# Contraction-split gate/up weight panels for the first and last expert pairs of the MoE loop, with matching SP prefetch and PE consumption

A Trainium2 kernel in raw Bass, reviewed for correctness before it was run.

## The reference

~~~python
import math
import jax, jax.numpy as jnp
from jax import lax
import numpy as np
D_MODEL = 1024
BATCH = 1
SEQ = 256
DEPTH = 2
DEC_BATCH = 8
DEC_SEQ = 4
PAST_LEN = 2048
PAGE_SIZE = 128
N_EVEN = (DEPTH + 1) // 2
N_ODD = DEPTH // 2
H_A = 4
DK_A = D_MODEL // 16
DV_A = D_MODEL // 8
GK_RANK = 16
GATE_NORM = 16.0
GLA_CHUNK = 16
POOL_WINDOWS = (2, 4, 8, 16)
POOL_CH = D_MODEL // 2
POOL_GROUP = POOL_CH // len(POOL_WINDOWS)
POOL_BUF = max(POOL_WINDOWS) - 1
IN_A = 2 * H_A * DK_A + 2 * H_A * DV_A + GK_RANK + POOL_CH
MIX_A = H_A * DV_A + POOL_CH
H_C = 4
DK_C = D_MODEL // H_C
DV_C = 2 * DK_C
RET_CHUNK = 64
IN_C = 2 * H_C * DK_C + 2 * H_C * DV_C
MIX_C = H_C * DV_C
N_EXPERTS = 64
N_GROUPS = 8
TOPK_GROUPS = 4
TOP_K = 8
D_EXPERT = D_MODEL // 4
D_SHARED = D_MODEL // 4
ROUTED_SCALE = 2.5
P_DIM = 256
ALPHA = (2.0 * DEPTH) ** 0.25
BETA = (8.0 * DEPTH) ** -0.25
NORM_EPS = 1e-5
kernel_name = 'gla_pool_retnet_moe_deepnorm_step'
F32 = jnp.float32
def layer_norm(x, g, b):
    xf = x.astype(F32)
    mu = jnp.mean(xf, axis=-1, keepdims=True)
    xc = xf - mu
    var = jnp.mean(xc * xc, axis=-1, keepdims=True)
    return (xc * lax.rsqrt(var + NORM_EPS) * g.astype(F32) + b.astype(F32)).astype(x.dtype)
def rms_norm(x):
    return x * lax.rsqrt(jnp.mean(x * x, axis=-1, keepdims=True) + NORM_EPS)
def chunked_linear_attention(q, k, v, log_a, s0, chunk):
    B, L, H, K = q.shape
    V = v.shape[-1]
    C = math.gcd(L, chunk)
    N = L // C
    def blocks(t):
        return jnp.moveaxis(t.reshape((B, N, C) + t.shape[2:]), 1, 0)
    causal = jnp.tril(jnp.ones((C, C), dtype=bool))
    def step(S, inp):
        qc, kc, vc, ac = inp
        b = jnp.cumsum(ac, axis=1)
        b_last = b[:, -1:]
        q_in = qc * jnp.exp(b)
        k_in = kc * jnp.exp(-b)
        o_inter = jnp.einsum('bchk,bhkv->bchv', q_in, S)
        att = jnp.einsum('bthk,bshk->bhts', q_in, k_in)
        att = jnp.where(causal, att, 0.0)
        o_intra = jnp.einsum('bhts,bshv->bthv', att, vc)
        k_dec = kc * jnp.exp(b_last - b)
        S_new = jnp.exp(b_last[:, 0])[..., None] * S + jnp.einsum('bshk,bshv->bhkv', k_dec, vc)
        return S_new, o_inter + o_intra
    S_fin, o = lax.scan(step, s0.astype(F32), (blocks(q), blocks(k), blocks(v), blocks(log_a)))
    o = jnp.moveaxis(o, 0, 1).reshape(B, L, H, V)
    return o, S_fin.astype(s0.dtype)
def rotate_every_two(x):
    x1 = x[..., 0::2]
    x2 = x[..., 1::2]
    return jnp.stack([-x2, x1], axis=-1).reshape(x.shape)
def rotate_xpos(x, pos):
    inv = 1.0 / jnp.power(10000.0, jnp.linspace(0.0, 1.0, DK_C // 2, dtype=F32))
    inv = jnp.repeat(inv, 2)
    ang = pos[:, None] * inv[None, :]
    sin = jnp.sin(ang)[None, :, None, :]
    cos = jnp.cos(ang)[None, :, None, :]
    return x * cos + rotate_every_two(x) * sin
def mix_even(x, s_gla, s_pool, start, w_in, w_gk2, b_gk, g_norm, w_pool, b_pool, pool_scale, w_out):
    B, L, _ = x.shape
    z = x @ w_in
    o1 = H_A * DK_A
    o2 = 2 * o1
    o3 = o2 + H_A * DV_A
    o4 = o3 + H_A * DV_A
    o5 = o4 + GK_RANK
    q = z[..., :o1].reshape(B, L, H_A, DK_A).astype(F32) * (DK_A ** -0.5)
    k = z[..., o1:o2].reshape(B, L, H_A, DK_A).astype(F32)
    v = z[..., o2:o3].reshape(B, L, H_A, DV_A).astype(F32)
    r = z[..., o3:o4]
    glr = z[..., o4:o5]
    u = z[..., o5:]
    log_a = jax.nn.log_sigmoid((glr @ w_gk2 + b_gk).astype(F32)).reshape(B, L, H_A, DK_A) / GATE_NORM
    o, s_gla_new = chunked_linear_attention(q, k, v, log_a, s_gla, GLA_CHUNK)
    o = rms_norm(o) * g_norm.astype(F32)
    o_a = o.reshape(B, L, H_A * DV_A) * jax.nn.silu(r.astype(F32))
    ext = jnp.concatenate([s_pool.astype(u.dtype), u], axis=1)
    cs = jnp.cumsum(ext.astype(F32), axis=1)
    cs = jnp.concatenate([jnp.zeros((B, 1, POOL_CH), F32), cs], axis=1)
    pos = start + jnp.arange(L, dtype=jnp.int32)
    uf = u.astype(F32)
    outs = []
    for gi, w in enumerate(POOL_WINDOWS):
        lo, hi = gi * POOL_GROUP, (gi + 1) * POOL_GROUP
        win = cs[:, POOL_BUF + 1:, lo:hi] - cs[:, POOL_BUF + 1 - w:POOL_BUF + 1 - w + L, lo:hi]
        cnt = jnp.minimum(pos + 1, w).astype(F32)[None, :, None]
        d = win / cnt - uf[..., lo:hi]
        outs.append(jnp.einsum('blc,cd->bld', d, w_pool[gi].astype(F32)) + b_pool[gi].astype(F32))
    pooled = jnp.concatenate(outs, axis=-1) * pool_scale.astype(F32)
    mixed = jnp.concatenate([o_a, pooled], axis=-1).astype(x.dtype)
    return mixed @ w_out, s_gla_new, ext[:, -POOL_BUF:]
def mix_odd(x, s_ret, start, w_in, w_out):
    B, L, _ = x.shape
    z = x @ w_in
    o1 = H_C * DK_C
    o2 = 2 * o1
    o3 = o2 + MIX_C
    pos = (start + jnp.arange(L, dtype=jnp.int32)).astype(F32)
    q = rotate_xpos(z[..., :o1].reshape(B, L, H_C, DK_C).astype(F32), pos)
    k = rotate_xpos(z[..., o1:o2].reshape(B, L, H_C, DK_C).astype(F32), pos) * (DK_C ** -0.5)
    v = z[..., o2:o3].reshape(B, L, H_C, DV_C).astype(F32)
    g = z[..., o3:]
    log_gamma = jnp.log1p(-jnp.exp2(-5.0 - jnp.arange(H_C, dtype=F32)))
    log_a = jnp.broadcast_to(log_gamma[None, None, :, None], (B, L, H_C, DK_C))
    o, s_new = chunked_linear_attention(q, k, v, log_a, s_ret, RET_CHUNK)
    o = rms_norm(o).reshape(B, L, MIX_C) * jax.nn.silu(g.astype(F32))
    return o.astype(x.dtype) @ w_out, s_new
def moe(x, w_router, router_bias, w_eg, w_eu, w_ed, w_sg, w_su, w_sd):
    B, L, D = x.shape
    xt = x.reshape(B * L, D)
    T = xt.shape[0]
    scores = jax.nn.sigmoid((xt @ w_router).astype(F32))
    sel = scores + router_bias.astype(F32)
    grp = sel.reshape(T, N_GROUPS, N_EXPERTS // N_GROUPS)
    gscore = jnp.sum(lax.top_k(grp, 2)[0], axis=-1)
    _, gidx = lax.top_k(gscore, TOPK_GROUPS)
    gmask = jnp.sum(jax.nn.one_hot(gidx, N_GROUPS, dtype=F32), axis=1)
    emask = jnp.repeat(gmask, N_EXPERTS // N_GROUPS, axis=1)
    masked = jnp.where(emask > 0, sel, -jnp.inf)
    _, eidx = lax.top_k(masked, TOP_K)
    wsel = jnp.take_along_axis(scores, eidx, axis=1)
    wsel = wsel / (jnp.sum(wsel, axis=-1, keepdims=True) + 1e-20) * ROUTED_SCALE
    gates = jnp.sum(jax.nn.one_hot(eidx, N_EXPERTS, dtype=F32) * wsel[..., None], axis=1)
    def expert_step(acc, ew):
        wg, wu, wd, gcol = ew
        h = jax.nn.silu(xt @ wg) * (xt @ wu)
        return acc + gcol[:, None] * (h @ wd).astype(F32), None
    acc, _ = lax.scan(expert_step, jnp.zeros((T, D), F32), (w_eg, w_eu, w_ed, gates.T))
    shared = ((jax.nn.silu(xt @ w_sg) * (xt @ w_su)) @ w_sd).astype(F32)
    return (acc + shared).astype(x.dtype).reshape(B, L, D)
def trunk(x, p, s_gla, s_pool, s_ret, start, W):
    new_gla, new_pool, new_ret = [], [], []
    for i in range(DEPTH):
        j = i // 2
        if i % 2 == 0:
            h, sg, sp = mix_even(x, s_gla[j], s_pool[j], start, W['w_in_a'][j], W['w_gk2'][j],
                                 W['b_gk'][j], W['g_norm_a'][j], W['w_pool'][j], W['b_pool'][j],
                                 W['pool_scale'][j], W['w_out_a'][j])
            new_gla.append(sg)
            new_pool.append(sp)
        else:
            h, sr = mix_odd(x, s_ret[j], start, W['w_in_c'][j], W['w_out_c'][j])
            new_ret.append(sr)
        x = layer_norm(ALPHA * x + h, W['ln1_g'][i], W['ln1_b'][i])
        f = moe(x, W['w_router'][i], W['router_bias'][i], W['w_exp_gate'][i], W['w_exp_up'][i],
                W['w_exp_down'][i], W['w_sh_gate'][i], W['w_sh_up'][i], W['w_sh_down'][i])
        x = layer_norm(ALPHA * x + f, W['ln2_g'][i], W['ln2_b'][i])
        gate = jax.nn.sigmoid((x @ W['w_ple_gate'][i]).astype(F32))
        x = (x.astype(F32) + gate * (p[i] @ W['w_ple_proj'][i]).astype(F32)).astype(x.dtype)
    return x, jnp.stack(new_gla), jnp.stack(new_pool), jnp.stack(new_ret)
def setup_inputs(seed: int = 0) -> dict:
    key = jax.random.key(seed)
    ks = jax.random.split(key, 40)
    def nrm(k, shape, scale):
        return jax.random.normal(k, shape, F32) * scale
    return {
        'x_prompt': nrm(ks[0], (BATCH, SEQ, D_MODEL), 1.0),
        'x_sample': nrm(ks[1], (DEC_BATCH, DEC_SEQ, D_MODEL), 1.0),
        'state_gla': nrm(ks[2], (N_EVEN, DEC_BATCH, H_A, DK_A, DV_A), 1.0),
        'state_pool': nrm(ks[3], (N_EVEN, DEC_BATCH, POOL_BUF, POOL_CH), 1.0),
        'state_ret': nrm(ks[4], (N_ODD, DEC_BATCH, H_C, DK_C, DV_C), 0.5),
        'p_prompt': nrm(ks[5], (DEPTH, BATCH, SEQ, P_DIM), 1.0),
        'p_sample': nrm(ks[6], (DEPTH, DEC_BATCH, DEC_SEQ, P_DIM), 1.0),
        'w_in_a': nrm(ks[7], (N_EVEN, D_MODEL, IN_A), D_MODEL ** -0.5),
        'w_gk2': nrm(ks[8], (N_EVEN, GK_RANK, H_A * DK_A), GK_RANK ** -0.5),
        'b_gk': nrm(ks[9], (N_EVEN, H_A * DK_A), 0.1),
        'g_norm_a': 1.0 + nrm(ks[10], (N_EVEN, DV_A), 0.02),
        'w_pool': nrm(ks[11], (N_EVEN, len(POOL_WINDOWS), POOL_GROUP, POOL_GROUP), POOL_GROUP ** -0.5),
        'b_pool': nrm(ks[12], (N_EVEN, len(POOL_WINDOWS), POOL_GROUP), 0.02),
        'pool_scale': 1.0 + nrm(ks[13], (N_EVEN, POOL_CH), 0.02),
        'w_out_a': nrm(ks[14], (N_EVEN, MIX_A, D_MODEL), BETA * MIX_A ** -0.5),
        'w_in_c': nrm(ks[15], (N_ODD, D_MODEL, IN_C), D_MODEL ** -0.5),
        'w_out_c': nrm(ks[16], (N_ODD, MIX_C, D_MODEL), BETA * MIX_C ** -0.5),
        'ln1_g': 1.0 + nrm(ks[17], (DEPTH, D_MODEL), 0.02),
        'ln1_b': nrm(ks[18], (DEPTH, D_MODEL), 0.02),
        'ln2_g': 1.0 + nrm(ks[19], (DEPTH, D_MODEL), 0.02),
        'ln2_b': nrm(ks[20], (DEPTH, D_MODEL), 0.02),
        'w_router': nrm(ks[21], (DEPTH, D_MODEL, N_EXPERTS), D_MODEL ** -0.5),
        'router_bias': nrm(ks[22], (DEPTH, N_EXPERTS), 0.01),
        'w_exp_gate': nrm(ks[23], (DEPTH, N_EXPERTS, D_MODEL, D_EXPERT), D_MODEL ** -0.5),
        'w_exp_up': nrm(ks[24], (DEPTH, N_EXPERTS, D_MODEL, D_EXPERT), D_MODEL ** -0.5),
        'w_exp_down': nrm(ks[25], (DEPTH, N_EXPERTS, D_EXPERT, D_MODEL), BETA * D_EXPERT ** -0.5),
        'w_sh_gate': nrm(ks[26], (DEPTH, D_MODEL, D_SHARED), D_MODEL ** -0.5),
        'w_sh_up': nrm(ks[27], (DEPTH, D_MODEL, D_SHARED), D_MODEL ** -0.5),
        'w_sh_down': nrm(ks[28], (DEPTH, D_SHARED, D_MODEL), BETA * D_SHARED ** -0.5),
        'w_ple_gate': nrm(ks[29], (DEPTH, D_MODEL, D_MODEL), D_MODEL ** -0.5),
        'w_ple_proj': nrm(ks[30], (DEPTH, P_DIM, D_MODEL), BETA * P_DIM ** -0.5),
    }
def reference(x_prompt, x_sample, state_gla, state_pool, state_ret, p_prompt, p_sample,
              w_in_a, w_gk2, b_gk, g_norm_a, w_pool, b_pool, pool_scale, w_out_a,
              w_in_c, w_out_c, ln1_g, ln1_b, ln2_g, ln2_b,
              w_router, router_bias, w_exp_gate, w_exp_up, w_exp_down,
              w_sh_gate, w_sh_up, w_sh_down, w_ple_gate, w_ple_proj):
    W = dict(w_in_a=w_in_a, w_gk2=w_gk2, b_gk=b_gk, g_norm_a=g_norm_a, w_pool=w_pool,
             b_pool=b_pool, pool_scale=pool_scale, w_out_a=w_out_a, w_in_c=w_in_c,
             w_out_c=w_out_c, ln1_g=ln1_g, ln1_b=ln1_b, ln2_g=ln2_g, ln2_b=ln2_b,
             w_router=w_router, router_bias=router_bias, w_exp_gate=w_exp_gate,
             w_exp_up=w_exp_up, w_exp_down=w_exp_down, w_sh_gate=w_sh_gate,
             w_sh_up=w_sh_up, w_sh_down=w_sh_down, w_ple_gate=w_ple_gate,
             w_ple_proj=w_ple_proj)
    B = x_prompt.shape[0]
    dt = x_prompt.dtype
    z_gla = jnp.zeros((N_EVEN, B, H_A, DK_A, DV_A), dt)
    z_pool = jnp.zeros((N_EVEN, B, POOL_BUF, POOL_CH), dt)
    z_ret = jnp.zeros((N_ODD, B, H_C, DK_C, DV_C), dt)
    y_prompt, gla_p, pool_p, ret_p = trunk(x_prompt, p_prompt, z_gla, z_pool, z_ret, 0, W)
    y_sample, gla_s, pool_s, ret_s = trunk(x_sample, p_sample, state_gla, state_pool, state_ret,
                                           PAST_LEN, W)
    return (y_prompt, y_sample, gla_p, pool_p, ret_p, gla_s, pool_s, ret_s)
_drawn_inputs = setup_inputs
def setup_inputs(seed=0):
    import zlib
    import numpy as np
    out = dict(_drawn_inputs(seed))
    spreads = {}
    factors = {}
    for name, (base, spread) in spreads.items():
        noise = np.random.default_rng([zlib.crc32(name.encode()), seed]).standard_normal(out[name].shape)
        drawn = base * np.exp(spread * noise) if base else spread * noise
        out[name] = __import__('jax').numpy.asarray(drawn.astype(out[name].dtype))
    for name, factor in factors.items():
        out[name] = (out[name] * factor).astype(out[name].dtype)
    return out
~~~

## The kernel before

This version passed the check below.

Parts that the change does not touch are left out, as marked.

~~~python
from contextlib import ExitStack
import numpy as np
import concourse.bass as bass
from concourse import mybir
F32 = mybir.dt.float32
F32R = mybir.dt.float32r
BF16 = mybir.dt.bfloat16
U32 = mybir.dt.uint32
I32 = mybir.dt.int32
ALU = mybir.AluOpType
ACT = mybir.ActivationFunctionType
AX = mybir.AxisListType
P = 128
D = 1024
SEQ = 256
NSEQ = 8
DSEQ = 4
PAST = 2048
TS = NSEQ * DSEQ
T = SEQ + TS
CH = [(0, 128), (128, 128), (256, TS)]
ORD = (0, 2, 1)
ORD1 = ((0, 1, 2), (0, 2, 1))
KC = D // P
DEPTH = 2
H = 4
DKA = 64
DVA = 128
RANK = 16
CA = 16
NCA = SEQ // CA
WINDOWS = (2, 4, 8, 16)
PBUF = 15
DKC = 256
DVC = 512
E = 64
EG = 8
TOPG = 4
TOPK = 8
DE = 256
ROUTED = 2.5
PD = 256
ALPHA = (2.0 * DEPTH) ** 0.25
EPS = 1e-5
BLK = 64
PAIRS = E // 2
HOME = 16
MOE_PANELS = 3 * PAIRS - 3
def pair_at(s, late=False):
    if not isinstance(s, int):
        return s - 1 if late else s
    return s if s < HOME else PAIRS - 1 if s == HOME else s - 1
SLOTS = 6
PW = 4096
FAR = 4096.0
COLS = 6
BIG = 1e30
EP = E + 8
LOOP_USES = {0: 2 * PAIRS, 1: 3 * PAIRS - 3, 2: 2 * PAIRS - 1}
# ... lines 60 to 64 left out
QCOL, KCOL, VCOL, RCOL, GCOL, UCOL = 0, 256, 512, 1024, 1536, 1552
# ... lines 66 to 73 left out
def constants():
    p = np.arange(P)
    common = [np.eye(P), (p[:, None] < p[None, :]) * 1.0,
              np.tile(np.arange(BLK * 5), (P, 1)),
              np.stack([p + o + 1 - (p + o + 1) % 2 for o, _ in CH] + [(p + o + 1) % 2 for o, _ in CH], 1),
              np.tile((np.arange(8)[None, :] < np.arange(8)[:, None]).reshape(-1), (P, 1)),
              np.tile(np.eye(TS), (4, 4)), np.tile(np.eye(E), (2, 1))]
# ... lines 81 to 87 left out
    even = [np.tile(1.0 - first, (P, 1)), causal * 1.0, causal_s * 1.0,
            (p[:, None] // CA == np.arange(8)[None, :]) * 1.0,
            ((p[:, None] // DSEQ) == np.arange(8)[None, :]) * 1.0,
            np.tile(inv.reshape(-1), (P, 1))]
    f = np.float32
    freq = (f(1.0) / np.power(f(10000.0), np.linspace(0.0, 1.0, DKC // 2, dtype=f), dtype=f)).astype(f)
    pos = np.concatenate([np.arange(SEQ), np.tile(PAST + np.arange(DSEQ), NSEQ)]).astype(f)
# ... lines 95 to 104 left out
    own = np.tile(s[None, :] // DSEQ == np.arange(NSEQ)[:, None], (P, 1, 1))
    qg = np.tile(gam[:, None] ** (s[None, :] % DSEQ + 1), (P, 1, 1))
# ... lines 107 to 209 left out
FIXED_BANKS = {("lists", 0): 0, ("lists", 1): 1, ("flag",): 2, ("rows", 0): 1, ("rows", 1): 2,
# ... lines 211 to 215 left out
ODD_GROUPS = ("qkh", "vv", "vstrips", "gg", "ratt", "kT", "kTs", "roT", "roTs", "sn", "sp", "rms", "out1", "oute1")
# ... lines 217 to 251 left out
def trunk(nc, A, O, C):
    GRP = plan_groups()
    PANELS = plan_panels()
# ... lines 255 to 258 left out
    LAST = {}
# ... lines 260 to 268 left out
    with ExitStack() as ctx:
        def sb(name, cols, dt=F32):
            return ctx.enter_context(nc.sbuf_tensor(name, [P, cols], dt))
        names = {}
        def sem(*name):
            key = "_".join(map(str, name))
            if key not in names:
                names[key] = ctx.enter_context(nc.semaphore(key))
            return names[key]
        W = sb("weights", SLOTS * PW)
# ... lines 279 to 281 left out
        CC = sb("const", C[0].shape[1])
        SIDE = sb("side", 2048)
        SMb = sb("small", 544)
        ASZ = 16830
        TOP = ASZ - 2 * PW
        EARLY = 16 * T
        AR = sb("arena", ASZ)
        SPLIT = sb("split", 1024, F32R)
        YLOW = sb("y_low", 1024, F32R)
        TOH = sb("token_rows", 2 * T, F32R)
        STATE = sb("state", 1024)
        PS = ctx.enter_context(nc.psum_tensor("ps", [P, 8, 512], F32))
        xd = nc.dram_tensor("x_rows", (T, D), F32, kind="Internal").ap()
        X = Xb[:, :].rearrange("p (j n) -> p j n", j=3)
        XT = XTb[:, :].rearrange("p (c t) -> p c t", c=KC)
        LN = LNb[:, :].rearrange("p (k n) -> p k n", k=2)
# ... lines 298 to 318 left out
        MTE = a.take(8 * T).rearrange("p (f t) -> p f t", f=8)
        CE = a.take(C[1].shape[1])
# ... lines 321 to 328 left out
        PUO = gate_ops[:, 0:512]
        bgk, gnorm, bpool, pscale = a.take(2), a.take(1), a.take(4), a.take(4)
        wpool = a.take(512)
        LXB = a.take(4 * T)
        LX, LB = (LXB[:, 2 * T * i:2 * T * i + 2 * T].rearrange("p (f t) -> p f t", f=2) for i in range(2))
        keys = a.take(4 * T)
        KDF, KI = (keys[:, 2 * T * i:2 * T * i + 2 * T].rearrange("p (f t) -> p f t", f=2) for i in range(2))
        RSE = [keys[:, 512 * i:512 * i + 512].rearrange("p (h t) -> p h t", h=4) for i in range(2)]
        EB = a.take(2 * T).rearrange("p (f t) -> p f t", f=2)
        QI = a.take(4 * T).rearrange("p (f k t) -> p f k t", f=2, k=2)
        EN = LX
        DD = LXB.rearrange("p (g t) -> p g t", g=4)
        assert a.at <= TOP
        V = a.take(3 * 512).rearrange("p (j n) -> p j n", j=3)
        UE = a.take(4 * (PBUF + SEQ)).rearrange("p (g t) -> p g t", g=4)
        US = a.take(4 * NSEQ * 19).rearrange("p (g b t) -> p g b t", g=4, b=NSEQ)
        PWK = [a.take(272) for _ in range(2)]
        USC = a.take(4 * TS).rearrange("p (g t) -> p g t", g=4)
        spl = a.take(512)
        SS = a.take(2 * 17 * 128).rearrange("p (f i v) -> p f i v", f=2, i=17)
        gs0 = LNb[:, :].rearrange("p (f b v) -> p f b v", f=2, b=8)
        KDM = SIDE[:, :].rearrange("p (i n) -> p i n", i=8)
        gsn = SIDE[:, :].rearrange("p (f b v) -> p f b v", f=2, b=8)
        SQE = XTb[:, 0:4 * T].rearrange("p (h t) -> p h t", h=4)
        AT = XTb[:, 4 * T:8 * T].rearrange("p (h t) -> p h t", h=4)
        a = Cut(AR[:, :], ASZ)
        MT = a.take(16 * T).rearrange("p (f t) -> p f t", f=16)
        CO = a.take(C[2].shape[1])
# ... lines 357 to 364 left out
        RV = [a.take(3 * 512).rearrange("p (j n) -> p j n", j=3) for _ in range(2)]
        RQ = a.take(4 * T).rearrange("p (f t) -> p f t", f=4)
        RT = a.take(2 * T).rearrange("p (f t) -> p f t", f=2)
        KD = a.take(2 * 256).rearrange("p (j n) -> p j n", j=2)
        KDB = [SPLIT[:, 256 * i:256 * i + 256] for i in range(2)]
        V4 = SPLIT[:, 512:1024]
        O4 = a.take(512)
        RSQ = a.take(4 * T).rearrange("p (f t) -> p f t", f=4)
# ... lines 373 to 375 left out
        QM = SIDE[:, 1024:1536].rearrange("p (e b t) -> p e b t", e=2, b=8)
        KS4 = SIDE[:, 1536:1792].rearrange("p (e a t) -> p e a t", e=2, a=4)
        KSC = SIDE[:, 1792:2048]
        ln = Cut(LNb[:, :], 2 * D)
        ROT = ln.take(4 * T).rearrange("p (f t) -> p f t", f=4)
        RAT = ln.take(384 + TS)
        KH = ln.take(256).bitcast(F32R)
        HOME_UP = [AR[:, TOP + PW * k:TOP + PW * k + PW] for k in range(2)]
        PP = AR[:, TOP:TOP + 3 * D].rearrange("p (j n) -> p j n", j=3)
        a = Cut(AR[:, 0:EARLY], EARLY)
        HSf = a.take(2 * T).rearrange("p (f t) -> p f t", f=2)
        PT = a.take(2 * T).rearrange("p (f t) -> p f t", f=2)
        SC, MSK = (a.take(3 * E).rearrange("p (j e) -> p j e", j=3) for _ in range(2))
        shared_home = a.at
        SEL, MK, MR, CUM = (a.take(3 * E).rearrange("p (j e) -> p j e", j=3) for _ in range(4))
        RPART = AR[:, a.at - 9 * E:a.at - 9 * E + T]
        PIN = a.take(3 * PD).rearrange("p (j n) -> p j n", j=3)
        WR = AR[:, EARLY:EARLY + KC * E]
        hid = Cut(AR[:, shared_home:a.at], a.at - shared_home)
        HS = [hid.take(DE) for _ in range(2)]
        HH = [hid.take(DE) for _ in range(2)]
        HT = [hid.take(2 * P).rearrange("p (c t) -> p c t", c=2) for _ in range(2)]
        OHF = WR[:, 0:3 * P].rearrange("p (j a k) -> p j a k", j=3, a=2)
        G8 = a.take(24 * 8).rearrange("p (g k) -> p g k", g=24)
        GS, RK = a.take(24), a.take(24)
        GT8, GE8 = (a.take(192) for _ in range(2))
        T8 = a.take(24).rearrange("p (j k) -> p j k", j=3)
        DEN = a.take(3)
        POS = a.take(3 * EP).rearrange("p (j e) -> p j e", j=3)
        TAB = a.take(3 * E * COLS // 2).bitcast(BF16).rearrange("p (j e k) -> p j e k", j=3, e=E)
        a = Cut(AR[:, EARLY + KC * E:TOP], TOP - EARLY - KC * E)
        OH = [a.take(3 * P // 2).bitcast(BF16).rearrange("p (j a k) -> p j a k", j=3, a=2) for _ in range(2)]
        YF = STATE[:, :]
        SHD = a.take(D)
        META = [a.take(2) for _ in range(2)]
        GI = [a.take(1).bitcast(U32) for _ in range(2)]
        XG = [a.take(D) for _ in range(2)]
        YHI, YLO = SPLIT[:, :], YLOW[:, :]
        TOK = [TOH[:, T * i:T * i + T] for i in range(2)]
        WSD = STATE[:, :], SHD
        HOME_DOWN = SIDE[:, :], LNb[:, :]
        XGT = [XTb[:, D * i:D * i + D].rearrange("p (c t) -> p c t", c=KC) for i in range(2)]
        SG = [SIDE[:, 512 * i:512 * i + 512] for i in range(2)]
        def halves_of(panel):
            return panel[:, 0:2048], panel[:, 2048:4096]
        def wp(num):
            s = num % SLOTS
            return W[:, s * PW:(s + 1) * PW]
# ... lines 424 to 438 left out
        def full(eng, name):
            b, u = GRP[name]
            eng.wait_ge(bank_full[b], u + 1)
        def emptied(eng, name):
            b, u = GRP[name]
            eng.wait_ge(bank_free[b], u + 1)
        def landed(eng, name):
            n = NUM[name]
            eng.wait_ge(slot_full[n % SLOTS], 32 * (n // SLOTS + 1))
        class Steps:
            def __init__(self, eng, s):
# ... lines 450 to 494 left out
        block = ctx.enter_context(nc.Block())
        def tokens(eng, dst, src, s):
            pr, sa = src
            eng.dma_start(dst[:, 0:2, :], pr.rearrange("(j p) n -> p j n", p=P)).then_inc(s, 16)
            eng.dma_start(dst[0:TS, 2, :], sa).then_inc(s, 16)
        def norm_place(l, k):
            return LN[:, 0, :], LN[:, 1, :]
# ... lines 502 to 505 left out
        def _(sp):
            def wait_slot(num):
                if num >= SLOTS:
                    g = LAST[num - SLOTS]
                    if g[0].startswith("moe"):
                        sp.wait_ge(bank_full[g[1]], GRP[(g[0],)][g[1]] + g[2])
                    else:
                        full(sp, g)
            def panel(name, parts):
                num = NUM[name]
                wait_slot(num)
                for dst, src in parts(wp(num)):
                    sp.dma_start(dst, src).then_inc(slot_full[num % SLOTS], 16)
            def split_cols(w, lo):
                s = w.rearrange("(p c) n -> p c n", c=KC)
                return lambda dst: [
                    (dst.rearrange("p (c n) -> p c n", c=KC)[:, 4 * k:4 * k + 4, :],
                     s[:, 4 * k:4 * k + 4, lo:lo + 512]) for k in range(2)]
            def out_rows(w, k0, lo):
                s = w.rearrange("(t p) n -> p t n", p=P)
                return lambda dst: [
                    (dst.rearrange("p (t n) -> p t n", t=8)[:, 4 * k:4 * k + 4, :],
                     s[:, k0 + 4 * k:k0 + 4 * k + 4, lo:lo + 512]) for k in range(2)]
            def two(a0, a1, how):
                return lambda dst: [(how(dst[:, 0:2048]), a0), (how(dst[:, 2048:4096]), a1)]
            def flat(x):
                return x
            sp.dma_start(ident, C[0][:, 0:P]).then_inc(sem("ident_in"), 16)
            for j in ORD:
                o, r = CH[j]
                src = A["x_prompt"][0][o:o + r, :] if j < 2 else A["x_sample"].rearrange("b s d -> (b s) d")
                sp.dma_start(X[0:r, j, :], src).then_inc(sem("x_in", j), 16)
            for l in range(DEPTH):
                if l % 2 == 0:
# ... lines 540 to 575 left out
                panel((f"shgu{l}",), two(rp(A["w_sh_gate"][l]), rp(A["w_sh_up"][l]), flat))
                n0 = NUM[(f"moe{l}",)]
                base = GRP[(f"moe{l}",)]
                def expert_panel(num, e0, k, dst=None, s=None):
                    dst = halves_of(wp(num)) if dst is None else dst
                    s = slot_full[num % SLOTS] if s is None else s
                    if k < 2:
                        halves = [(A["w_exp_gate"], e0 + k), (A["w_exp_up"], e0 + k)]
                    else:
                        halves = [(A["w_exp_down"], e0), (A["w_exp_down"], e0 + 1)]
                    for q, (w, e) in enumerate(halves):
                        if isinstance(e, int):
                            src = w[l, e:e + 1]
                        else:
                            src = w[l, bass.ds(e, 1)]
                        c = KC if k < 2 else 2
                        sp.dma_start(dst[q],
                                     src.rearrange("o (p c) n -> (o p) (c n)", c=c)).then_inc(s, 16)
                for pr in range(2):
                    for k in range(3):
                        if NUM[(f"shgu{l}",)] + 4 == n0 + 3 * pr + k:
                            if l % 2 == 0:
                                full(sp, ("oTs",))
                                sp.wait_ge(sem("even_out"), 16 * (2 + NSEQ + 2 * H))
                            else:
                                sp.wait_ge(sem("headmix", 1), H)
                                states_out(sp)
                            sp.dma_start(WR, A["w_router"][l].rearrange("(p c) n -> p (c n)", c=KC)).then_inc(sem("router_in"), 16)
                            sp.dma_start(rbias, A["router_bias"][l:l + 1, :].broadcast_to([P, E])).then_inc(sem("rbias_in"), 16)
                            for m in range(2):
                                expert_panel(None, E - 2, m, halves_of(HOME_UP[m]), sem("home_in"))
                            sp.wait_ge(phase_end, 4 * (2 * l + 1))
                            tokens(sp, PIN, (A["p_prompt"][l, 0], A["p_sample"][l].rearrange("b s d -> (b s) d")), sem("p_in"))
                            for f in range(2):
                                sp.dma_start(WSD[f], A["w_sh_down"][l, P * f:P * f + P, :]).then_inc(sem("shared_down_in"), 16)
                        if 3 * pr + k == 5:
                            for q in range(2):
                                if q:
                                    sp.wait_ge(sem("x_affine", l, 1), 3)
                                sp.dma_start(HOME_DOWN[q], A["w_exp_down"][l, E - 2 + q].rearrange("(p c) n -> p (c n)", c=2)
                                             ).then_inc(sem("home_in"), 16)
                        wait_slot(n0 + 3 * pr + k)
                        expert_panel(n0 + 3 * pr + k, 2 * pr, k)
                sp.wait_ge(sem("flag_ready"), l + 1)
                go = sp.value_load(flagi[0:1, 0:1], min_val=0, max_val=1)
                def two_pairs(it, late):
                    for u in range(1 if isinstance(it, int) else 2):
                        for k in range(3):
                            if k == 2:
                                sp.wait_ge(bank_full[1], base[1] + 3 * (u - 1 + late) + 6 * it)
                            else:
                                sp.wait_ge(bank_full[0], base[0] + 2 * (u + late) - 3 + 4 * it)
                            expert_panel(n0 + 3 * u + k, 4 * it + 2 * u, k)
                with sp.Fori(1, HOME // 2 + 1) as it:
                    two_pairs(it, 0)
                with sp.Fori(HOME // 2 + 1, PAIRS // 2 - 1) as it:
                    two_pairs(it, 1)
                two_pairs(PAIRS // 2 - 1, 1)
                tp = lambda w: w.rearrange("(f p) n -> p f n", p=P)
                panel((f"proj{l}",), lambda dst: [
                    (dst[:, 1024 * f:1024 * f + 1024], tp(A["w_ple_proj"][l])[:, f, :]) for f in range(2)])
                for n in range(2):
                    panel((f"pg{l}", n), split_cols(A["w_ple_gate"][l], 512 * n))
                for b in range(2):
                    sp.wait_ge(bank_full[b], base[b] + LOOP_USES[b])
                with sp.If(go > 0):
                    sp.sem_inc(sem("ov_y", l), 1)
                    with sp.Fori(0, 4) as m:
                        with sp.Fori(0, PAIRS) as pr:
                            sp.wait_ge(sem("ov_y", l), m * PAIRS + pr + 1)
                            for k in range(3):
                                dst = wp(n0 + MOE_PANELS - 3 + k)
                                for q in range(2):
                                    w = (A["w_exp_gate"], A["w_exp_up"])[q] if k < 2 else A["w_exp_down"]
                                    e = 2 * pr + (k if k < 2 else q)
                                    sp.dma_start(dst[:, 2048 * q:2048 * q + 2048],
                                                 w[l, bass.ds(e, 1)].rearrange("o (p c) n -> (o p) (c n)", c=KC if k < 2 else 2)
                                                 ).then_inc(sem("ov_w", l), 16)
                    sp.wait_ge(sem("ov_y", l), 4 * PAIRS + 1)
                sp.nop()
        def even_pe(pe, st, begin, end, feat, tok):
# ... lines 657 to 667 left out
            landed(pe, ("qk",))
            w = wp(NUM[("qk",)]).rearrange("p (c n) -> p c n", c=KC)
            for f in range(4):
                feat(("qk", f), lambda c: w[:, c, P * f:P * f + P])
            landed(pe, ("v",))
            w1 = wp(NUM[("v",)]).rearrange("p (c n) -> p c n", c=KC)
            for j, (o, r) in enumerate(CH):
                tok(("v", j), lambda c: XT[:, c, o:o + r], lambda c: w1[:, c, :], r, KC)
            nb = NSEQ * PBUF
# ... lines 677 to 701 left out
            landed(pe, ("u",))
            w2 = wp(NUM[("u",)]).rearrange("p (c n) -> p c n", c=KC)
            for f in range(4):
                feat(("u", f), lambda c: w2[:, c, P * f:P * f + P])
# ... lines 706 to 710 left out
            for nm, n in (("puT", PBUF), ("usT", TS)):
                ps = begin((nm,))
                for g in range(4):
                    src = UE[:, g, SEQ:SEQ + PBUF] if nm == "puT" else USC[:, g, :]
                    last = pe.transpose(ps[0:n, P * g:P * g + P], src, ident)
                end(last, (nm,))
            landed(pe, ("r",))
            w3 = wp(NUM[("r",)]).rearrange("p (c n) -> p c n", c=KC)
            for j in range(2):
                for f in range(2 * j, 2 * j + 2):
# ... lines 721 to 769 left out
        def odd_pe(pe, st, begin, end, feat, tok, fold, transpose_x):
            for kind, h, i in odd_schedule():
                V = RV[h % 2]
# ... lines 773 to 875 left out
        def _(pe):
# ... lines 877 to 884 left out
            def end(ins, name):
                b, u = GRP[name]
                ins.then_inc(bank_full[b], 1)
                st.last = (bank_full[b], u + 1)
            def transpose_x(tag, j, ready=None):
# ... lines 890 to 932 left out
            for l in range(DEPTH):
# ... lines 934 to 978 left out
                end(last, (f"router{l}",))
                sg = wp(NUM[(f"shgu{l}",)]).rearrange("p (m c n) -> p m c n", m=2, c=KC)
                def shared(f):
                    feat((f"sh{l}", f), lambda c: sg[:, f // 2, c, P * (f % 2):P * (f % 2) + P])
# ... lines 983 to 989 left out
                ps = begin((f"scores{l}",))
                for j, (o, r) in enumerate(CH):
                    last = pe.matmul(ps[0:r, E * j:E * j + E], RPART[:, o:o + r], fold_halves, start=True, stop=True)
                end(last, (f"scores{l}",))
# ... lines 994 to 998 left out
                ps = begin((f"cum{l}",))
                for j, (o, r) in enumerate(CH):
                    for jj in range(j):
                        pe.matmul(ps[0:r, E * j:E * j + E], ones[:, 0:r], MSK[:, jj, :], start=(jj == 0), stop=False)
# ... lines 1003 to 1007 left out
                base = GRP[(f"moe{l}",)]
                n0 = NUM[(f"moe{l}",)]
                def meta(u, pr, ps):
                    for j, (o, r) in enumerate(CH):
                        tb = TAB[0:r, j].rearrange("p e k -> p (e k)")
                        rhs = tb[:, 12 * pr:12 * pr + 12] if isinstance(pr, int) else tb[:, bass.ds(12 * pr, 12)]
                        last = pe.matmul(ps[:, 0:12], OH[u][0:r, j].rearrange("p a k -> p (a k)"), rhs,
                                         start=(j == 0), stop=(j == 2))
                    return last
                def sums(j, n, u, stop=False):
# ... lines 1018 to 1022 left out
                    for y in (YHI, YLO):
                        last = pe.matmul(bank((f"sum{l}", j, n)), TOK[u][:, P * j:P * j + P], y[:, 512 * n:512 * n + 512],
                                         start=False, stop=stop and y is YLO, skip_group_check=True)
                    return last
                def rows(u, q, ps):
                    for c in range(4):
                        for j, (o, r) in enumerate(CH):
                            xc = X[0:r, j, :].rearrange("p (m c) -> p c m", c=KC)
                            last = pe.matmul(ps[:, c * P:c * P + P], xc[:, 4 * q + c, :],
                                             OHF[0:r, j].rearrange("p a k -> p (a k)"), start=(j == 0), stop=(j == 2))
                    return last
                def turn_rows(u, q, ps):
                    xc = XG[u].rearrange("p (m c) -> p c m", c=KC)
                    for c in range(4):
                        last = pe.transpose(ps[:, c * P:c * P + P], xc[:, 4 * q + c, :], ident)
                    return last
                def gate_up(u, w, ps):
                    for c in range(KC):
                        for s in range(2):
                            rhs = w[s].rearrange("p (m c n) -> p m c n", m=2, c=KC)[:, :, c, :]
                            last = pe.matmul(ps[64 * s:64 * s + 64, :], XGT[u][:, c, 64 * s:64 * s + 64], rhs,
                                             start=(c == 0), stop=(c == KC - 1))
                    return last
                def turn_hidden(u, ps):
                    hc = HH[u].rearrange("p (m c) -> p c m", c=2)
                    for c in range(2):
                        last = pe.transpose(ps[:, c * P:c * P + P], hc[:, c, :], ident)
                    return last
                def down(u, n, w, ps):
                    wd = [x.rearrange("p (c n) -> p c n", c=2) for x in w]
                    for c in range(2):
                        for s in range(2):
                            last = pe.matmul(ps[64 * s:64 * s + 64, :], HT[u][:, c, 64 * s:64 * s + 64],
                                             wd[s][:, c, 512 * n:512 * n + 512], start=(c == 0), stop=(c == 1))
                    return last
                for k in range(2):
                    pe.wait_ge(sem("onehot", l), k + 1)
                    end(meta(k, k, begin((f"lists{l}", k))), (f"lists{l}", k))
                pe.wait_ge(sem("colmax"), l + 1)
                ps = begin((f"flag{l}",))
                end(pe.transpose(ps[0:1, 0:P], colmax, ident), (f"flag{l}",))
                pe.wait_ge(sem("shared_down_in"), 32 * (l + 1))
                for f in range(2):
                    emptied(pe, (f"sh{l}", 2 + f))
                for j, (o, r) in enumerate(CH):
                    for n in range(2 if j < 2 else 1):
                        ps = begin((f"sum{l}", j, n))
# ... lines 1070 to 1081 left out
                for q in range(2):
                    end(turn_rows(0, q, begin((f"rows{l}", q))), (f"rows{l}", q))
                assert next(order) == (f"moe{l}",)
                for q in range(2):
                    emptied(pe, (f"rows{l}", q))
                for b in range(3):
                    pe.wait_ge(bank_free[b], base[b])
                def two_pairs(it, late=False):
                    for u in range(2):
                        v = 1 - u
                        pr = 2 * it + u
                        first = isinstance(it, int) and it == 0 and u == 0
                        tail = isinstance(it, int) and it == PAIRS // 2 - 1
                        last = tail and u == 1
                        home = isinstance(pr, int) and pr == HOME
                        ring = n0 + 3 * (u - 1 if late or isinstance(pr, int) and pr > HOME else u)
                        if home:
                            pe.wait_ge(sem("home_in"), 96 * (l + 1))
                        else:
                            for n in range(ring, ring + 2):
                                pe.wait_ge(slot_full[n % SLOTS], 32 * (n // SLOTS + 1) + 32 * it)
                        pe.wait_ge(bank_free[0], base[0] + uses(0, pr, 0))
                        gate_up(u, HOME_UP if home else [wp(ring), wp(ring + 1)], PS[:, 0, :]).then_inc(bank_full[0], 1)
                        pe.wait_ge(bank_free[1], base[1] + uses(1, pr, 0))
                        if not last:
                            pe.wait_ge(sem("gathered", v), 8 * PAIRS * l + 16 + 16 * (it + u))
                            turn_rows(v, 0, PS[:, 1, :]).then_inc(bank_full[1], 1)
                            pe.wait_ge(bank_free[2], base[2] + uses(2, pr, 0))
                            turn_rows(v, 1, PS[:, 2, :]).then_inc(bank_full[2], 1)
                        if not first:
                            pe.wait_ge(sem("token_onehot", l), pr)
                            pe.wait_ge(sem("y_split", l), pr)
                            for n in range(2):
                                sums(0, n, v)
                        if not tail:
                            pe.wait_ge(sem("onehot", l), pr + 3)
                            pe.wait_ge(bank_free[1], base[1] + uses(1, pr, 1))
                            meta(u, pair_at(pr + 2, late), PS[:, 1, :]).then_inc(bank_full[1], 1)
                        pe.wait_ge(bank_free[0], base[0] + uses(0, pr, 1))
                        pe.wait_ge(bank_free[2], base[2] + uses(2, pr, 0 if last else 1))
                        turn_hidden(u, PS[:, 2, :]).then_inc(bank_full[2], 1)
                        if not first:
                            for n in range(2):
                                sums(1, n, v)
                            sums(2, 0, v)
                        pe.wait_ge(bank_free[2], base[2] + uses(2, pr, 1 if last else 2))
                        if home:
                            wd = HOME_DOWN
                        else:
                            n = ring + 2
                            wd = halves_of(wp(n))
                            pe.wait_ge(slot_full[n % SLOTS], 32 * (n // SLOTS + 1) + 32 * it)
                        down(u, 0, wd, PS[:, 0, :]).then_inc(bank_full[0], 1)
                        pe.wait_ge(bank_free[1], base[1] + uses(1, pr, 0 if last else 1 if tail else 2))
                        down(u, 1, wd, PS[:, 1, :]).then_inc(bank_full[1], 1)
                two_pairs(0)
                with pe.Fori(1, HOME // 2 - 2) as it:
                    two_pairs(it)
                for it in range(HOME // 2 - 2, HOME // 2 + 1):
                    two_pairs(it)
                with pe.Fori(HOME // 2 + 1, PAIRS // 2 - 1) as it:
                    two_pairs(it, True)
                two_pairs(PAIRS // 2 - 1)
                pe.wait_ge(sem("token_onehot", l), PAIRS)
                pe.wait_ge(sem("y_split", l), PAIRS)
# ... lines 1147 to 1153 left out
                end(sums(1, 1, 1, True), (f"sum{l}", 1, 1))
                last_panels = [wp(n0 + MOE_PANELS - 3 + k) for k in range(3)]
                with pe.If(go > 0):
                    with pe.Fori(0, 4) as m:
                        with pe.Fori(0, PAIRS) as pr:
                            s = m * PAIRS + pr
                            pe.wait_ge(sem("ov_onehot", l), s + 1)
# ... lines 1161 to 1165 left out
                            pe.wait_ge(sem("ov_w", l), 96 * s + 96)
                            gate_up(0, last_panels[0:2], PS[:, 0, :]).then_inc(sem("ov_gu", l), 1)
                            pe.wait_ge(sem("ov_hidden", l), s + 1)
                            turn_hidden(0, PS[:, 2, :]).then_inc(sem("ov_hT", l), 1)
# ... lines 1170 to 1181 left out
                landed(pe, (f"proj{l}",))
                proj = wp(NUM[(f"proj{l}",)])[:, 0:2048].rearrange("p (f n) -> p f n", f=2)
                def project(j):
                    o, r = CH[j]
# ... lines 1186 to 1213 left out
        def _(act):
            st = Steps(act, sem("act_steps"))
            def copy(dst, src, **k):
                return act.activation(dst, src, ACT.Copy, **k)
            def x_half(tag, chunks):
# ... lines 1219 to 1248 left out
            for l in range(DEPTH):
# ... lines 1250 to 1410 left out
                go = act.value_load(flagi[0:1, 0:1], min_val=0, max_val=1)
                def two_pairs(it):
                    for u in range(2):
                        pr = 2 * it + u
                        tail = isinstance(it, int) and it > 0
                        last = tail and u == 1
                        act.wait_ge(bank_full[0], base[0] + uses(0, pr, 1))
                        act.activation(HS[u], PS[:, 0, 0:DE], ACT.Silu).then_inc(sem("silu", l), 1)
                        if not last:
                            for q in range(2):
                                act.wait_ge(bank_full[1 + q], base[1 + q] + uses(1 + q, pr, 1))
                                rows(1 - u, q, PS[:, 1 + q, :]).then_inc(bank_free[1 + q], 1)
                        act.wait_ge(bank_full[2], base[2] + uses(2, pr, 1 if last else 2))
                        copy(HT[u], PS[:, 2, 0:256].rearrange("p (c t) -> p c t", c=2)).then_inc(bank_free[2], 1)
                        act.wait_ge(bank_full[0], base[0] + uses(0, pr, 2))
                        copy(YF[:, 0:512], PS[:, 0, :]).then_inc(bank_free[0], 1)
                        act.wait_ge(bank_full[1], base[1] + uses(1, pr, 1 if last else 2 if tail else 3))
                        copy(YF[:, 512:1024], PS[:, 1, :]).then_inc(bank_free[1], 1)
                two_pairs(0)
# ... lines 1430 to 1687 left out
        def experts_dve(dve, st, TT, TSc, STT, l, x_affine, affine, norm):
# ... lines 1689 to 1774 left out
            st.run(dve.tensor_copy(TAB[:, :, :, 2], MR))
            def onehot(u, pr, off, dst=None):
                pos = POS[:, :, 2 * pr:2 * pr + 2] if isinstance(pr, int) else POS[:, :, bass.ds(2 * pr, 2)]
                it_ = iota[:, 0:BLK] if isinstance(off, int) else iota[:, bass.ds(off, BLK)]
# ... lines 1779 to 1812 left out
            go = dve.value_load(flagi[0:1, 0:1], min_val=0, max_val=1)
            def two_pairs(it, late=False):
                for u in range(2):
                    v = 1 - u
                    pr = 2 * it + u
                    tail = isinstance(it, int) and it == PAIRS // 2 - 1
                    last = tail and u == 1
                    dve.wait_ge(bank_full[0], base[0] + uses(0, pr, 1))
                    dve.wait_ge(sem("silu", l), pr + 1)
                    hidden(u).then_inc(bank_free[0], 1)
                    token_onehot(u).then_inc(sem("token_onehot", l), 1)
                    if not tail:
                        dve.wait_ge(bank_full[1], base[1] + uses(1, pr, 2))
                        dve.wait_ge(sem("token_onehot", l), pr + 1)
                        meta(u, PS[:, 1, :]).then_inc(bank_free[1], 1)
                        onehot(v, pair_at(pr + 3, late), 0).then_inc(sem("onehot", l), 1)
                        dve.wait_ge(bank_free[1], base[1] + uses(1, pr, 2))
                        dve.wait_ge(sem("gathered", u), 8 * PAIRS * l + 16 * it + 16)
# ... lines 1831 to 2066 left out
        def experts_pool(pool, st, store, l):
# ... lines 2068 to 2083 left out
            for u in range(2):
                pool.wait_ge(sem("gather_rows"), PAIRS * l + u + 1)
                gather(u, sem("gathered", u))
            def two_pairs(it):
                for u in range(2):
                    pr = 2 * it + u
                    if isinstance(it, int) and u == 0:
                        pool.wait_ge(bank_full[1], base[1])
                        pool.wait_ge(bank_full[2], base[2])
                    else:
                        pool.wait_ge(bank_full[1], base[1] + 3 * pr - 2)
                        pool.wait_ge(bank_full[2], base[2] + 2 * pr - 1)
                    pool.wait_ge(sem("gather_rows"), PAIRS * l + pr + 3)
                    gather(u, sem("gathered", u))
            two_pairs(0)
            with pool.Fori(1, PAIRS // 2 - 1) as it:
                two_pairs(it)
            pool.wait_ge(bank_full[1], base[1] + uses(1, PAIRS - 1, 0))
            norm_rows(pool, l, 2)
            st.last = None
        @block.gpsimd
        def _(pool):
# ... lines 2106 to 2114 left out
            st.last = None
            def store(dst, src, s):
                pool.dma_start(dst, src).then_inc(s, 16)
            for l in range(DEPTH):
                if l % 2 == 0:
# ... lines 2120 to 2132 left out
_INS = ['x_prompt', 'x_sample', 'state_gla', 'state_pool', 'state_ret', 'p_prompt', 'p_sample',
# ... lines 2134 to 2137 left out
_OUTS = [("y_prompt", (1, SEQ, D)), ("y_sample", (NSEQ, DSEQ, D)), ("gla_prompt", (1, 1, H, DKA, DVA)),
# ... lines 2139 to 2141 left out
def kernel(**inputs):
# ... lines 2143 to 2148 left out
    for name in _INS:
        a = _np.ascontiguousarray(inputs[name])
        arrays[f"in_{name}"] = a
        args[name] = nc.dram_tensor(f"in_{name}", a.shape, _mybir.dt.from_np(a.dtype), kind="ExternalInput").ap()
    tables = []
    for i, a in enumerate(constants()):
        arrays[f"table_{i}"] = a
        tables.append(nc.dram_tensor(f"table_{i}", a.shape, F32, kind="ExternalInput").ap())
    outs = {n: nc.dram_tensor(f"out_{n}", s, F32, kind="ExternalOutput").ap() for n, s in _OUTS}
# ... lines 2158 to 2161 left out
~~~

## The change

The first and last expert pairs should start their gate/up matmuls as soon as one weight panel has landed, not two. For those pairs each panel now holds half of the contraction for both experts and both matrices, and `gate_up_halves` waits per panel and accumulates across the two. After the first half of pair 0, PE raises `half_consumed`, so SP can refill that ring slot earlier. The SP loop peels trip 1 to use that signal, and its final trip loads the last streamed pair in the new layout.

~~~diff
--- before.py
+++ after.py
@@ -590,8 +590,14 @@
                             src = w[l, bass.ds(e, 1)]
                         c = KC if k < 2 else 2
                         sp.dma_start(dst[q],
                                      src.rearrange("o (p c) n -> (o p) (c n)", c=c)).then_inc(s, 16)
+                def contraction_panel(num, e0, k):
+                    s = slot_full[num % SLOTS]
+                    dst = wp(num).rearrange("p (s m x) -> p s m x", s=2, m=2)
+                    for m, w in enumerate((A["w_exp_gate"], A["w_exp_up"])):
+                        src = w[l, e0:e0 + 2].rearrange("e (p c) n -> p e (c n)", c=KC)
+                        sp.dma_start(dst[:, :, m, :], src[:, :, 1024 * k:1024 * k + 1024]).then_inc(s, 16)
                 for pr in range(2):
                     for k in range(3):
                         if NUM[(f"shgu{l}",)] + 4 == n0 + 3 * pr + k:
                             if l % 2 == 0:
@@ -614,24 +620,33 @@
                                     sp.wait_ge(sem("x_affine", l, 1), 3)
                                 sp.dma_start(HOME_DOWN[q], A["w_exp_down"][l, E - 2 + q].rearrange("(p c) n -> p (c n)", c=2)
                                              ).then_inc(sem("home_in"), 16)
                         wait_slot(n0 + 3 * pr + k)
-                        expert_panel(n0 + 3 * pr + k, 2 * pr, k)
+                        if pr == 0 and k < 2:
+                            contraction_panel(k + n0, 0, k)
+                        else:
+                            expert_panel(n0 + 3 * pr + k, 2 * pr, k)
                 sp.wait_ge(sem("flag_ready"), l + 1)
                 go = sp.value_load(flagi[0:1, 0:1], min_val=0, max_val=1)
-                def two_pairs(it, late):
-                    for u in range(1 if isinstance(it, int) else 2):
+                def two_pairs(it, late, pairs=2):
+                    for u in range(pairs):
                         for k in range(3):
                             if k == 2:
                                 sp.wait_ge(bank_full[1], base[1] + 3 * (u - 1 + late) + 6 * it)
+                            elif isinstance(it, int) and it == 1 and u + k == 0:
+                                sp.wait_ge(sem("half_consumed"), l + 1)
                             else:
                                 sp.wait_ge(bank_full[0], base[0] + 2 * (u + late) - 3 + 4 * it)
-                            expert_panel(n0 + 3 * u + k, 4 * it + 2 * u, k)
-                with sp.Fori(1, HOME // 2 + 1) as it:
+                            if isinstance(it, int) and it > 1 and k < 2:
+                                contraction_panel(n0 + 6 * it + 3 * (u - 1) + k, 4 * it, k)
+                            else:
+                                expert_panel(n0 + 3 * u + k, 4 * it + 2 * u, k)
+                two_pairs(1, 0, 2)
+                with sp.Fori(2, HOME // 2 + 1) as it:
                     two_pairs(it, 0)
                 with sp.Fori(HOME // 2 + 1, PAIRS // 2 - 1) as it:
                     two_pairs(it, 1)
-                two_pairs(PAIRS // 2 - 1, 1)
+                two_pairs(PAIRS // 2 - 1, 1, 1)
                 tp = lambda w: w.rearrange("(f p) n -> p f n", p=P)
                 panel((f"proj{l}",), lambda dst: [
                     (dst[:, 1024 * f:1024 * f + 1024], tp(A["w_ple_proj"][l])[:, f, :]) for f in range(2)])
                 for n in range(2):
@@ -1042,8 +1057,20 @@
                             rhs = w[s].rearrange("p (m c n) -> p m c n", m=2, c=KC)[:, :, c, :]
                             last = pe.matmul(ps[64 * s:64 * s + 64, :], XGT[u][:, c, 64 * s:64 * s + 64], rhs,
                                              start=(c == 0), stop=(c == KC - 1))
                     return last
+                def gate_up_halves(u, ring, it, ps):
+                    for k in range(2):
+                        n = ring + k
+                        pe.wait_ge(slot_full[n % SLOTS], 32 * (n // SLOTS + 1) + 32 * it)
+                        w = wp(n).rearrange("p (s m c n) -> p s m c n", s=2, m=2, c=4)
+                        for c in range(4):
+                            for s in range(2):
+                                last = pe.matmul(ps[64 * s:64 * s + 64, :], XGT[u][:, 4 * k + c, 64 * s:64 * s + 64],
+                                                 w[:, s, :, c, :], start=(k == 0 and c == 0), stop=(k == 1 and c == 3))
+                        if it == 0 and k == 0:
+                            last.then_inc(sem("half_consumed"), 1)
+                    return last
                 def turn_hidden(u, ps):
                     hc = HH[u].rearrange("p (m c) -> p c m", c=2)
                     for c in range(2):
                         last = pe.transpose(ps[:, c * P:c * P + P], hc[:, c, :], ident)
@@ -1096,13 +1123,16 @@
                         home = isinstance(pr, int) and pr == HOME
                         ring = n0 + 3 * (u - 1 if late or isinstance(pr, int) and pr > HOME else u)
                         if home:
                             pe.wait_ge(sem("home_in"), 96 * (l + 1))
-                        else:
+                        elif not (first or last):
                             for n in range(ring, ring + 2):
                                 pe.wait_ge(slot_full[n % SLOTS], 32 * (n // SLOTS + 1) + 32 * it)
                         pe.wait_ge(bank_free[0], base[0] + uses(0, pr, 0))
-                        gate_up(u, HOME_UP if home else [wp(ring), wp(ring + 1)], PS[:, 0, :]).then_inc(bank_full[0], 1)
+                        if first or last:
+                            gate_up_halves(u, ring, it, PS[:, 0, :]).then_inc(bank_full[0], 1)
+                        else:
+                            gate_up(u, HOME_UP if home else [wp(ring), wp(ring + 1)], PS[:, 0, :]).then_inc(bank_full[0], 1)
                         pe.wait_ge(bank_free[1], base[1] + uses(1, pr, 0))
                         if not last:
                             pe.wait_ge(sem("gathered", v), 8 * PAIRS * l + 16 + 16 * (it + u))
                             turn_rows(v, 0, PS[:, 1, :]).then_inc(bank_full[1], 1)
~~~

## The check

The check is the build for the chip, then a run in the instruction-level simulator with its race detector on. The run must end, and the outputs must be finite and agree with the reference within bounds. The ways it can end:

A. it passes
B. a data race: two accesses to the same memory (SBUF, PSUM or DRAM) that nothing orders, a PSUM bank conflict among them
C. a semaphore race: a wait that different increments can meet, or an increment or clear that is not ordered with a wait and can change what the wait sees
D. deadlock or hang: instructions wait on each other for ever, whether the build finds the cycle, the simulator stops, or the run times out
E. NaN or inf turns up in an output or on the way
F. wrong values: finite, but they differ from the reference by more than the check allows
G. a read of memory that was never written or still holds another tile's data, or an access out of bounds
H. the build refuses the kernel: no space, an operand or instruction that the hardware rules do not allow, or a check of the builder such as low-precision accumulation
I. the chip stops the program with an error

## The review, before the run

Let j be the streamed pair and s the PE step. The ring has six slots, and panel n0+3j+k sits in slot (n0+3j+k) % 6. PAIRS is 32, so j runs 0..30. The last pair, j=30, owns panels n0+90..n0+92. `last_panels = [wp(n0 + MOE_PANELS - 3 + k) ...]` agrees, since MOE_PANELS is 93.

**Final SP trip (least trusted).** `two_pairs(PAIRS // 2 - 1, 1, 1)` runs with it=15, u=0.
- For k<2 it calls `contraction_panel(n0 + 6 * it + 3 * (u - 1) + k, 4 * it, k)`. The number is n0+90-3+k = n0+87+k, which is slot n0+3+k modulo 6.
- For k=2 it still calls `expert_panel(n0 + 3 * u + k, ...)`, slot n0+2, which is correct.
- PE at s=31 has u=1 and pr>HOME, so `ring` = n0. `gate_up_halves` therefore reads slots n0 and n0+1.

The `u - 1` suits PE's numbering, where j=30 falls at u=1. SP handles j=30 at u=0, so the two gate/up panels land three slots away.

**What occupies those slots.** Slots n0+3 and n0+4 hold panels n0+87 and n0+88, the gate/up weights of j=29, which PE reads at s=30.
- SP's wait before the write is `base[0] + 2 * (u + late) - 3 + 4 * it` = base+59. That is the gate_up of s=29 (2·29+1), which read j=28.
- The gate_up of s=30 is use 61, so nothing orders the new DMA after that read.
- Nothing orders it after the j=29 loads either. SP issued those after use 57 and never waits for them to land. The DMA page of the Trainium skill says that DMAs on one queue do not order each other's writes.

The result is a write/write overlap between DMAs and a DMA write against PE's reads, both on the same SBUF bytes.

**Semaphore consequences.** `slot_full` of slot n0+3 receives 32 extra increments. PE's s=30 wait for the j=29 count can be met partly by the j=30 DMAs. Slot n0 stays at 32·(n0//6+1)+32·14, while s=31 waits for +32·15. Later `proj` and `pg` panels go to slots n0+3..n0+5, so that wait would never be met. This hang comes after the overlap.

**Checked and found safe:**
- First panels: `contraction_panel(k + n0, 0, k)` uses slots n0 and n0+1. Two DMAs of 16 give the 32 that PE expects.
- Layout: the destination is p,(s m x) with x=1024. The source slice `1024 * k` is chunks 4k..4k+3 of 256 columns. PE views it as (s m c n) with c=4 and uses `XGT[u][:, 4 * k + c, ...]`, so it matches.
- Accumulation: start is only at k=0,c=0 and stop only at k=1,c=3. The experts occupy separate halves of the partitions, as before.
- `half_consumed`: one increment per layer against `l+1`. It is attached to the last matmul reading panel 0 and guards only the j=2,k=0 refill. Panel 1 still waits for base+1.
- Peeled trip 1: u=0,1 both run as ordinary `expert_panel` loads. `Fori(2, 9)` and `Fori(9, 15)` cover j=4..29 with no trip lost.
- The final k=2 wait is base[1]+90, the last bank 1 use of s=29, so slot n0+2 is free.
- Expert index `4 * it` = 60 is right for j=30.
- `last` in `gate_up_halves` is rebound before return, so bank_full[0] fires on the final matmul.
- No new SBUF or PSUM is allocated. Dtypes are unchanged.

**Which failure shows first.** The misplaced DMA is issued right after s=29's gate_up, before s=30 can read its weights. The memory conflict therefore exists at that write. The ambiguous semaphore count follows when the DMA completes, and the starved wait at s=31 comes later still. Without the detector the run would hang.

Chances: A 2%, B 66%, C 13%, D 14%, E 1%, F 2%, G 1%, H 1%, I 0%.

Forecast: B.

## The result

The version failed with a data race.

~~~text
RaceCondition: Single-core race (core 0)
WRITE(weights) without proper synchronization with prior op WRITE(weights) that updates panel_landed_4 to 496, but this WRITE only waited on panel_landed_4 >= 480. Both are SDMA packets (numbered per (queue, engine) ring, over the whole run, in the order their producers registered them): prior is packets on HWDGE queue of SP (qSPDynamicHW) engines 0,1,2,3,4,5,6,7,8,9,10,11,12,13,14,15 (#221 on engine 0); current is packets on HWDGE queue of SP (qSPDynamicHW) engines 0,1,2,3,4,5,6,7,8,9,10,11,12,13,14,15 (#227 on engine 0): same ring (engine 0), but no packet from #221 up to (not including) #22 [cut]
Prior Instruction I-251 :  SP DMACopy out=[dt.float32@weights_set+16384:[[24576, 128], [1, 2048]], R64[SP_bcreg0_lo:SP_bcreg0_hi]] in=[dt.float32@in_w_exp_gate_set:R[SP_tmp_249][[2048, 128], [1, 2048]], R64[SP_bcreg0_lo:SP_bcreg0_hi]] queue=qSPDynamicHW mode=Copy oob_is_err=True cce_op=AluOpType.bypass single_packet=False ant_dge_precooked=True  update:S[panel_landed_4]+=16
Current Instruction I-270 :  SP DMACopy wait:S[bank_full_0]>=70 out=[dt.float32@weights_set+16384:[[24576, 128], [2048, 2], [1, 1024]]] in=[dt.float32@in_w_exp_gate_set+15728640:[[2048, 128], [262144, 2], [1, 1024]]] queue=qSPDynamicHW mode=Copy oob_is_err=True cce_op=AluOpType.bypass single_packet=False ant_dge_precooked=True  update:S[panel_landed_4]+=16
~~~

## The repair

A later version passed the same check. Against the failing version:

~~~diff
--- before.py
+++ after.py
@@ -631,19 +631,19 @@
                     for u in range(pairs):
                         for k in range(3):
                             if k == 2:
                                 sp.wait_ge(bank_full[1], base[1] + 3 * (u - 1 + late) + 6 * it)
                             elif isinstance(it, int) and it == 1 and u + k == 0:
                                 sp.wait_ge(sem("half_consumed"), l + 1)
                             else:
                                 sp.wait_ge(bank_full[0], base[0] + 2 * (u + late) - 3 + 4 * it)
                             if isinstance(it, int) and it > 1 and k < 2:
-                                contraction_panel(n0 + 6 * it + 3 * (u - 1) + k, 4 * it, k)
+                                contraction_panel(n0 + 6 * it + k, 4 * it, k)
                             else:
                                 expert_panel(n0 + 3 * u + k, 4 * it + 2 * u, k)
                 two_pairs(1, 0, 2)
                 with sp.Fori(2, HOME // 2 + 1) as it:
                     two_pairs(it, 0)
                 with sp.Fori(HOME // 2 + 1, PAIRS // 2 - 1) as it:
                     two_pairs(it, 1)
                 two_pairs(PAIRS // 2 - 1, 1, 1)
                 tp = lambda w: w.rearrange("(f p) n -> p f n", p=P)
~~~

## Why

**The fault.** In the failing version, SP's last trip loads the last streamed pair (j=30) with

`contraction_panel(n0 + 6 * it + 3 * (u - 1) + k, 4 * it, k)`

That trip is `two_pairs(PAIRS // 2 - 1, 1, 1)`, so it=15 and u=0. The first argument becomes n0+90-3+k = n0+87+k. Streamed pair j owns panels n0+3j to n0+3j+2, so n0+87 and n0+88 belong to j=29. Pair j=30 owns n0+90 and n0+91.

The term `3 * (u - 1)` matches PE's numbering, where `ring = n0 + 3 * (u - 1 if late or ...` and the last step (pr=31) has u=1. SP loads the same pair at u=0. The offset is therefore three panels, half of the six-slot ring.

**Reading the message.**
- Both writes start at `weights_set+16384`. With 4096 columns per slot that is slot 4, so n0 % 6 = 1.
- The current DMA reads `in_w_exp_gate_set+15728640` = 60 · 262144, which is expert 60 of layer 0. Its shape `[2048, 2], [1, 1024]` is that of `contraction_panel`. It is the gate write for k=0.
- It waits `bank_full_0>=70`. The code gives base[0] + 2·1 - 3 + 60 = base[0] + 59, so base[0] = 11. Use 59 is PE's gate/up of step 29, which reads j=28.
- Through that wait SP knows what PE had itself waited for. For slot 4 that was step 28: `32 * (n // SLOTS + 1) + 32 * it` with it=14 and n=n0-3. The printed 480 gives n // 6 = 0, so n0 = 7. It proves that j=27 had landed.
- Panel n0+87 = 94 is in slot 4 with 94 // 6 = 15. Its two DMAs take the count from 480 to 496 and then 512. The prior write, "updates panel_landed_4 to 496", is therefore j=29's gate half. It was issued in the loop `Fori(HOME // 2 + 1, PAIRS // 2 - 1)` at it=14, u=1, k=0.

Nothing SP has waited for says that this DMA has landed when the misplaced DMA writes 1024 of the same columns. Both run on the SP queue, which alone the detector does not accept as an order.

**Further consequences, not run.** PE reads slot 4 at step 30, and no wait puts the misplaced write after that read. Step 30 waits for 512 on slot 4, a count the extra increments can help fill. Step 31 waits for 64 + 480 = 544 on slot 1, where the last panel, n0+84 = 91, leaves 512. PE's wait comes before the gate/up that is use 63 of bank 0. SP would be held no later than `sp.wait_ge(bank_full[b], base[b] + LOOP_USES[b])`, which needs use 64. Any later panel for slot 1 comes after that wait, so PE and SP would wait for each other.

**The repair.** Its one changed line is `contraction_panel(n0 + 6 * it + k, 4 * it, k)`. At it=15 the panels are n0+90 and n0+91, in slots 1 and 2, where step 31 reads and counts them. The wait for base[0]+59 now fits. Step 29's gate/up was the last reader of those slots, and PE's own wait there proves that their earlier loads had landed. This cures the fault, since it corrects the destination and the semaphore together and changes no wait. The repaired version passed, so the peeled trip, `half_consumed` and the half-contraction layout needed no change.

**Not settled.** The run stopped at the first race. Which bytes would have survived in slot 4, and whether the hang would have followed, were not observed.

## On a chip

It would do harm on a chip as well. The DMA page of the Trainium skill says that DMAs on one queue are not ordered in their writes, so pair 29's weights could be mixed with or replaced by pair 30's. By the code, PE's wait for 544 on slot 1 would then never be met; neither effect was run on a chip.

## The review in hindsight

The review found the fault and chose the right letter. The deciding step was to put it=15 and u=0 into the panel number and compare the result with PE's `ring` for the same pair: "The `u - 1` suits PE's numbering, where j=30 falls at u=1. SP handles j=30 at u=0".

It then asked what occupied the wrong slots and what the wait base+59 proved about them. It concluded that "Nothing orders it after the j=29 loads either", which is the write/write pair that the tool reported.

It also ranked the outcomes by time, placing the overlap before the ambiguous count and the starved wait at step 31. That separated B from C and D. The 480 and 496 of the message agree with its accounting. No real flaw shows in the parts that the run can test.

## What to carry to other kernels

When a producer and a consumer walk one ring with different loop phases, put the peeled trip's numbers into both index formulas and check that they give the same slot and the same semaphore count. A wait that frees one slot need not free another, so a correct wait beside a wrong panel number can still be a race. Count what the wait proves about the slot actually written, including whether that slot's previous load has landed. Being on the same DMA queue does not order two writes.
